# A change to a kernel

A Trainium2 kernel in Tile. Each change is traced through the code before it is run; then its result is given, and at the end why.

## The inputs

From the reference program:

~~~python
D_MODEL = 1024
BATCH = 1
SEQ = 1024
DEPTH = 2
MIX_WIDTH = D_MODEL
A_WIDTH = MIX_WIDTH // 2
B_WIDTH = MIX_WIDTH - A_WIDTH
A_HEADS = 4
A_V_HEAD = A_WIDTH // A_HEADS
A_QK_HEAD = A_V_HEAD // 2
B_HEAD = 64
B_Q_HEADS = B_WIDTH // B_HEAD
B_KV_HEADS = 2
B_REP = B_Q_HEADS // B_KV_HEADS
GRID_W = 64
ROPE_THETA = 10000.0
NUM_BUCKETS = 32
MAX_DISTANCE = 128
Q_BLOCK = 128
EPS = 1e-6
SPLIT_SIZES = [A_WIDTH, A_WIDTH, A_WIDTH, A_WIDTH,
               B_WIDTH, B_KV_HEADS * B_HEAD, B_KV_HEADS * B_HEAD, B_WIDTH]
IN_COLS = sum(SPLIT_SIZES)
SPLIT_POINTS = [int(v) for v in np.cumsum(SPLIT_SIZES)[:-1]]
kernel_name = "hymba_diffattn_gqa_axialrope_encoder"
_drawn_inputs = setup_inputs
def setup_inputs(seed: int = 0) -> dict:
    key = jax.random.key(seed)
    ks = jax.random.split(key, 10)
    f32 = jnp.float32
    x = jax.random.normal(ks[0], (BATCH, SEQ, D_MODEL), f32)
    rel_bias = 0.5 * jax.random.normal(ks[1], (NUM_BUCKETS, A_HEADS), f32)
    pre_norm_g = 1.0 + 0.05 * jax.random.normal(ks[2], (DEPTH, D_MODEL), f32)
    w_in = jax.random.normal(ks[3], (DEPTH, D_MODEL, IN_COLS), f32) * D_MODEL ** -0.5
    diff_lambda = 0.1 * jax.random.normal(ks[4], (DEPTH, 4, A_QK_HEAD), f32)
    diff_subln_g = 1.0 + 0.05 * jax.random.normal(ks[5], (DEPTH, A_V_HEAD), f32)
    q_norm_g = 1.0 + 0.05 * jax.random.normal(ks[6], (DEPTH, B_HEAD), f32)
    k_norm_g = 1.0 + 0.05 * jax.random.normal(ks[7], (DEPTH, B_HEAD), f32)
    w_out = jax.random.normal(ks[8], (DEPTH, MIX_WIDTH, D_MODEL), f32) * MIX_WIDTH ** -0.5
    post_norm_g = 1.0 + 0.05 * jax.random.normal(ks[9], (DEPTH, D_MODEL), f32)
    return {"x": x, "rel_bias": rel_bias, "pre_norm_g": pre_norm_g, "w_in": w_in,
            "diff_lambda": diff_lambda, "diff_subln_g": diff_subln_g,
            "q_norm_g": q_norm_g, "k_norm_g": k_norm_g, "w_out": w_out,
            "post_norm_g": post_norm_g}
def setup_inputs(seed=0):
    import zlib
    import numpy as np
    out = dict(_drawn_inputs(seed))
    spreads = {}
    factors = {'q_norm_g': 8.0, 'k_norm_g': 8.0}
    for name, (base, spread) in spreads.items():
        noise = np.random.default_rng([zlib.crc32(name.encode()), seed]).standard_normal(out[name].shape)
        drawn = base * np.exp(spread * noise) if base else spread * noise
        out[name] = __import__('jax').numpy.asarray(drawn.astype(out[name].dtype))
    for name, factor in factors.items():
        out[name] = (out[name] * factor).astype(out[name].dtype)
    return out
~~~

## The kernel

This version passes the check below. Parts that the changes do not touch are left out, as marked.

~~~python
import math
from contextlib import ExitStack
import concourse.bass as bass
import concourse.tile as tile
from concourse import mybir
from concourse.masks import make_identity
from concourse._compat import with_exitstack
F32 = mybir.dt.float32
F32R = mybir.dt.float32r
AF = mybir.ActivationFunctionType
ALU = mybir.AluOpType
AX = mybir.AxisListType
PSUM = bass.MemoryType.PSUM
DRAM = bass.MemoryType.DRAM
P = 128
S = 1024
D = 1024
NT = 8
# ... lines 19 to 26 stand in the diff
C_AQ, C_AK, C_AV, C_AG, C_BQ, C_BK, C_BG = 0, 512, 1024, 1536, 2048, 2560, 2816
@with_exitstack
# ... lines 29 to 34 stand in the diff
    sb = pool("sb", bufs=1)
    sm = pool("sm", bufs=1)
    ps = pool("ps", bufs=1, space=PSUM)
    dr = pool("dr", bufs=1, space=DRAM)
    uid = [0]
    def nm(p):
        uid[0] += 1
        return f"{p}{uid[0]}"
    def h_tile(shape, dt=F32):
        return sb.tile(shape, dt, tag="h", name=nm("h"), bufs=10)
    def w_tile(shape, dt=F32R):
        return sb.tile(shape, dt, tag="w", name=nm("w"), bufs=8)
    def e_tile(shape=(P, 1024), dt=F32):
        return sb.tile(list(shape), dt, tag="e", name=nm("e"), bufs=6)
    def y_tile(shape=(P, D), dt=F32):
        return sb.tile(list(shape), dt, tag="y", name=nm("y"), bufs=8)
    def o_tile(shape=(P, 512)):
        return sb.tile(list(shape), F32, tag="o", name=nm("o"), bufs=2)
    def s_tile(n=1, tag="s", bufs=12):
        return sm.tile([P, n], F32, tag=f"{tag}{n}", name=nm("s"), bufs=bufs)
    def ps_s(shape=(P, 1024), dt=F32):
        return ps.tile(list(shape), dt, tag="S", name=nm("pS"), bufs=2)
    def ps_t(shape=(P, 512), dt=F32):
        return ps.tile(list(shape), dt, tag="T", name=nm("pT"), bufs=2)
    def ps_o():
        return ps.tile([P, 512], F32, tag="O", name=nm("pO"), bufs=2)
    def d_tile(shape, name):
        return dr.tile(shape, F32, tag=name, name=name)
    def f(t):
        return t.bitcast(F32)
    def bcast_row(row, n):
        return row.broadcast_to([P, n])
# ... lines 67 to 99 stand in the diff
        per = 2048 // n
        for k0 in range(0, NK, per):
            raw = h_tile([P, per, n])
            hi = w_tile([P, per, n])
            lo = w_tile([P, per, n])
            step = per // 2
            for q in range(2):
                r0 = (k0 + q * step) * P
# ... lines 108 to 122 stand in the diff
            a, b = k // 4, k % 4
            mm3(dst, h[0][a][:, b, c0:c0 + P], h[1][a][:, b, c0:c0 + P], w[0][k], w[1][k], k)
    def mm_col(dst, h, w, cb):
        cs = slice(cb * P, cb * P + P)
        for k in range(NK):
            a, b = k // 4, k % 4
            mm3(dst, w[0][k][:, cs], w[1][k][:, cs], h[0][a][:, b, :], h[1][a][:, b, :], k)
    rep_d = d_tile([4, P, 2048], "rep_d")
    def build_bias_rows():
        rbT = s_tile(4, "rbT", 1)
        nc.sync.dma_start(rbT[:32], rel_bias)
        line_d = d_tile([4, 2048], "line_d")
        for j in range(2):
            oh = e_tile()
            nc.sync.dma_start(oh[:32], onehot[:, j * 1024:j * 1024 + 1024])
# ... lines 138 to 146 stand in the diff
    def prep(l):
        lam_init = 0.8 - 0.6 * math.exp(-0.3 * l)
        gsub = cst.tile([P, P], F32, tag="gsub", name=f"gsub{l}")
        neglam = cst.tile([P, 1], F32, tag="neglam", name=f"neglam{l}")
        tabs = h_tile([P, 4, NT, 64])
        dl = o_tile((P, 4, 64))
        nc.sync.dma_start(dl, diff_lambda[l:l + 1].broadcast_to([P, 4, 64]))
# ... lines 154 to 166 stand in the diff
            g = cst.tile([P, 64], F32, tag="ng", name=nm("ng"))
            gs = cst.tile([P, 64], F32, tag="ngs", name=nm("ngs"))
# ... lines 169 to 178 stand in the diff
    def first_weights(l):
        return load_w(w_in[l], C_BK, 256), load_w(w_in[l], C_BQ)
    def layer(l, hT, w_kv, w_q, tabs, gsub, neglam):
        last = l == DEPTH - 1
        lam_init = 0.8 - 0.6 * math.exp(-0.3 * l)
        wl = w_in[l]
        aq_d = d_tile([4, 64, 4, 1024], f"aq_d{l}")
        ak_d = d_tile([4, 2, P, S], f"ak_d{l}")
        av_d = d_tile([4, P, 2, NT, P], f"av_d{l}")
        bq_d = d_tile([4, P, 4, 512], f"bq_d{l}")
        bk_d = d_tile([P, 2, 2, S], f"bk_d{l}")
        bv_d = d_tile([P, 2, NT, P], f"bv_d{l}")
        ys = [None] * NT
        def gate_post(t, gi, src):
# ... lines 193 to 219 stand in the diff
            kk = e_tile((P, 2, 64))
# ... lines 221 to 229 stand in the diff
            def later():
# ... lines 231 to 255 stand in the diff
                                      f(sq_).rearrange("p (h j) c -> p h j c", j=2)[:, :, j, :])
            return later
        def av_post(t, src):
            sv = e_tile((P, 2, 512), F32R)
            split(sv[:, 0, :], sv[:, 1, :], src)
            for hl in range(2):
                nc.sync.dma_start(av_d[:, :, hl, t, :].rearrange("h p c -> p h c"),
                                  f(sv)[:, hl, :].rearrange("p (h c) -> p h c", c=P))
        queue = []
        def tok_chunk(w, post, n=512, tiles=range(NT), delay=2):
            for j, t in enumerate(tiles):
                pt = ps_o() if j % 2 else ps_s((P, 512))
                mm_tok(pt[:, :n], hT, t, w)
                while len(queue) >= delay:
                    queue.pop(0)()
                more = post(t, pt[:, :n])
                if more:
                    queue.append(more)
        def col_chunk(w, scale, store):
            for cb in range(4):
                pt = ps_s()
                for th in range(2):
                    mm_col(pt[:, th * 512:th * 512 + 512], hT[th], w, cb)
                    if queue and (cb or th):
# ... lines 280 to 287 stand in the diff
            for i in range(2):
                for c in range(2):
                    nc.sync.dma_start(dst[:, :, 2 * i + c, :],
                                      parts[i][c * 64:c * 64 + 64].rearrange("d (t k) -> d t k", k=P))
        def store_k(h, parts):
            for i in range(2):
                nc.sync.dma_start(ak_d[h, i], parts[i])
        lo4, hi4 = range(4), range(4, 8)
        tok_chunk(w_kv, bkv_post, 256, lo4, KD)
        tok_chunk(w_q, bq_post, 512, lo4, QD)
        tok_chunk(w_kv, bkv_post, 256, hi4, KD)
# ... lines 299 to 349 stand in the diff
            q = h_tile([P, 1536], F32R)
            for half in range(2):
                nc.sync.dma_start(f(q)[half * 64:half * 64 + 64, :1024], aq_d[h, :, g, :])
            nc.sync.dma_start(f(q)[:, 1024:], bq_d[h, :, g, :])
            return q
        def load_ak(h):
            K = h_tile([P, 2, S], F32R)
            for i in range(2):
                nc.sync.dma_start(f(K)[i * 64:i * 64 + 64], ak_d[h, i].rearrange("(c p) t -> p c t", p=64))
            T5 = h_tile([P, 1920])
            rows_h = rep_d[h]
            nc.sync.dma_start(T5, bass.AP(tensor=rows_h.tensor, offset=rows_h.offset + 127,
                                          ap=[[2047, P], [1, 1920]]))
            return K, T5
        def load_av(h):
            V = h_tile([P, 2, NT, P], F32R)
            nc.sync.dma_start(f(V), av_d[h])
            return V
        def load_bk(kv):
# ... lines 369 to 508 stand in the diff
            g_pre = e_tile()
            nc.sync.dma_start(g_pre, bcast_row(pre_norm_g[l + 1:l + 2, :], D))
        def mm_out(dst, yT, w):
            for k in range(NK):
                mm3(dst, yT[0][:, k, :], yT[1][:, k, :], w[0][k], w[1][k], k)
        def y_transposed(t):
            if t == NT - 1:
                yT = [e_tile((P, NK, P), F32R) for _ in range(2)]
            else:
                both = h_tile([P, 2, NK, P], F32R)
                yT = [both[:, i] for i in range(2)]
            for kh in range(2):
# ... lines 521 to 527 stand in the diff
        yTs = [y_transposed(0)]
        yn = [None] * NT
        ss = [[None] * NT for _ in range(2)]
        def out_half(nh, t, pY):
            if nh == 0:
# ... lines 533 to 549 stand in the diff
                nc.sync.dma_start(x1_d[rows, :], yn[t])
                prenorm_a(yn[t], g_pre, yn[t], xt)
        w = load_w(w_out[l], 0)
        for t in range(NT):
            pY = ps_o()
            mm_out(pY, yTs[t], w)
            if t + 1 < NT:
                yTs.append(y_transposed(t + 1))
            out_half(0, t, pY)
        w = load_w(w_out[l], 512)
        nxt = None
        if not last:
            nxt = (*first_weights(l + 1), *prep(l + 1))
        hN = []
        for t in range(NT):
            pY = ps_o()
            mm_out(pY, yTs[t], w)
            out_half(1, t, pY)
            finish(t)
            if not last:
                if t in (3, 6):
                    hN.append(new_h(t // 4))
                for u in {3: range(4), 6: (4, 5, 6), 7: (7,)}.get(t, ()):
                    prenorm_b(u, yn[u], hN[-1])
        return hN, nxt
    hT = [new_h(0), new_h(1)]
    given = None
    for t in range(NT):
        xt = y_tile()
        nc.sync.dma_start(xt, x[0, t * P:(t + 1) * P, :])
        if t == 0:
            g0 = e_tile()
            nc.sync.dma_start(g0, bcast_row(pre_norm_g[0:1, :], D))
        if t == 1:
            first = first_weights(0)
        if t == 4:
            given = (*first, *prep(0))
            build_bias_rows()
        ht = e_tile()
        prenorm_a(xt, g0, ht, ht)
        prenorm_b(t, ht, hT[t // 4])
    for l in range(DEPTH):
        hT, given = layer(l, hT, *given)
def _constants():
    import numpy as np
    rel = np.arange(2047) - 1023
    n = np.abs(rel)
    large = 8 + (np.log(np.maximum(n, 1).astype(np.float32) / np.float32(8))
                 / np.float32(math.log(16)) * np.float32(8)).astype(np.int32)
    bucket = np.where(rel > 0, 16, 0) + np.where(n < 8, n, np.minimum(large, 15))
    onehot = np.zeros((32, 2048), np.float32)
    onehot[bucket, np.arange(2047)] = 1.0
    inv = np.float32(10000.0) ** (-np.arange(0, 32, 2, dtype=np.float32) / np.float32(32))
    tok = np.arange(S)
    ang = np.concatenate([(tok // 64).astype(np.float32)[:, None] * inv,
                          (tok % 64).astype(np.float32)[:, None] * inv], axis=1)
    cos, sin = np.cos(ang), np.sin(ang)
    c2 = np.repeat(cos, 2, axis=1)
    s2 = np.stack([-sin, sin], axis=-1).reshape(S, 64)
    rope = np.stack([c2, s2]).reshape(2, NT, P, 64).transpose(2, 0, 1, 3)
    return onehot, np.ascontiguousarray(rope.astype(np.float32))
_INS = ['x', 'rel_bias', 'pre_norm_g', 'w_in', 'diff_lambda', 'diff_subln_g', 'q_norm_g', 'k_norm_g',
        'w_out', 'post_norm_g']
_OUTS = [((1, 1024, 1024), 'float32')]
def kernel(**inputs):
# ... lines 615 to 617 left out
    from concourse import mybir as _mybir
    from concourse.bass_utils import run_bass_kernel_spmd as _run
# ... lines 620 to 624 left out
    arrays, args = {}, []
    for name, a in named.items():
        arrays[f"in_{name}_dram"] = a
        args.append(nc.dram_tensor(f"in_{name}_dram", a.shape, _mybir.dt.from_np(a.dtype), kind="ExternalInput").ap())
    for i, (shape, dtype) in enumerate(_OUTS):
        dt = _mybir.dt.from_np(_np.dtype(dtype))
        args.append(nc.dram_tensor(f"out_{i}_dram", shape, dt, kind="ExternalOutput").ap())
    with _tile.TileContext(nc) as tc:
        hybrid_encoder(tc, *args)
    r = _run(nc, [arrays], core_ids=[0])
    got = tuple(r.results[0][f"out_{i}_dram"] for i in range(len(_OUTS)))
    return got[0]
~~~

## The check

Each version is built for the chip and then run in the instruction-level simulator with its race detector on. The run must end, and the outputs must be finite and agree with the reference within bounds. A version can fail by a data race, a semaphore race, a deadlock, NaN or inf, wrong values, a read of memory that it has not written, or a refusal by the build. The simulator fills memory that was never written with NaN and refuses most reads of bytes that still belong to an earlier tile. Tile gives a tile its slot at its first write; tiles of one tag take their slots in the order in which the code first writes them, while other ready work may be reordered; a deadlock over slots is found when the kernel is built.

## Change 1, to the kernel above

~~~diff
--- before.py
+++ after.py
@@ -19,8 +19,10 @@
 NK = 8
 DEPTH = 2
 EPS = 1e-6
-TD = 3
-PH = ()
+AD = 3
+BD = 2
+CD = 1
+PH = None
 YD = 2
 QD = 3
 KD = 3
@@ -29,6 +31,19 @@
 def hybrid_encoder(ctx, tc, x, rel_bias, pre_norm_g, w_in, diff_lambda, diff_subln_g,
                    q_norm_g, k_norm_g, w_out, post_norm_g, onehot, rope, out):
     nc = tc.nc
+    inorder = []
+    class Engine:
+        def __init__(self, eng):
+            self.eng = eng
+        def __getattr__(self, name):
+            fn = getattr(self.eng, name)
+            def call(*args, **kw):
+                ins = fn(*args, **kw)
+                if self.eng in inorder:
+                    tc.keep_in_program_order(ins)
+                return ins
+            return call
+    pe, dve, act, gps = Engine(nc.tensor), Engine(nc.vector), Engine(nc.scalar), Engine(nc.gpsimd)
     def pool(name, **kw):
         return ctx.enter_context(tc.tile_pool(name=name, **kw))
     cst = pool("cst", bufs=1)
@@ -67,33 +82,33 @@
     ident_w = e_tile((P, P))
     make_identity(nc, ident_w)
     identr = cst.tile([P, P], F32R, tag="identr", name="identr")
-    nc.vector.tensor_copy(identr, ident_w)
+    dve.tensor_copy(identr, ident_w)
     ident = f(identr)
     mhalf = cst.tile([P, 16], F32, tag="mhalf", name="mhalf")
-    nc.gpsimd.memset(mhalf, -0.5)
+    gps.memset(mhalf, -0.5)
     x1_d = d_tile([S, D], "x1_d")
     def rpow(dst, src, scale, eps):
         n = src.shape[-1]
-        nc.vector.tensor_scalar(dst, src, scale, eps, ALU.mult, ALU.add)
-        nc.gpsimd.tensor_tensor(dst, dst, mhalf[:, :n], ALU.pow)
+        dve.tensor_scalar(dst, src, scale, eps, ALU.mult, ALU.add)
+        gps.tensor_tensor(dst, dst, mhalf[:, :n], ALU.pow)
     def split(hi, lo, src):
-        nc.scalar.copy(hi, src)
-        nc.vector.tensor_tensor(lo, src, f(hi), ALU.subtract)
+        act.copy(hi, src)
+        dve.tensor_tensor(lo, src, f(hi), ALU.subtract)
     def new_h(th):
         return [[h_tile([P, 4, 512], F32R) for _ in range(2)] for _ in range(2)]
     def prenorm_a(xt, g, ht, junk):
         ss = s_tile()
-        nc.scalar.activation(junk, xt, AF.Square, accum_out=ss)
+        act.activation(junk, xt, AF.Square, accum_out=ss)
         rs = s_tile()
         rpow(rs, ss, 1.0 / D, EPS)
-        nc.vector.scalar_tensor_tensor(ht, xt, rs, g, ALU.mult, ALU.mult)
+        dve.scalar_tensor_tensor(ht, xt, rs, g, ALU.mult, ALU.mult)
     def prenorm_b(t, ht, hT):
         c0 = (t % 4) * P
         for kh in range(2):
             pT = ps_t((P, 4, P))
             for i in range(4):
                 k = kh * 4 + i
-                nc.tensor.transpose(pT[:, i, :], ht[:, k * P:(k + 1) * P], ident)
+                pe.transpose(pT[:, i, :], ht[:, k * P:(k + 1) * P], ident)
             split(hT[0][kh][:, :, c0:c0 + P], hT[1][kh][:, :, c0:c0 + P], pT)
     def load_w(src, c0, n=512):
         his, los = [], []
@@ -108,15 +123,15 @@
                 sl = slice(q * step, q * step + step)
                 nc.sync.dma_start(raw[:, sl, :],
                                   src[r0:r0 + step * P, c0:c0 + n].rearrange("(k p) c -> p k c", p=P))
-                nc.scalar.copy(hi[:, sl, :], raw[:, sl, :])
-                nc.gpsimd.tensor_tensor(lo[:, sl, :], raw[:, sl, :], f(hi[:, sl, :]), ALU.subtract)
+                act.copy(hi[:, sl, :], raw[:, sl, :])
+                gps.tensor_tensor(lo[:, sl, :], raw[:, sl, :], f(hi[:, sl, :]), ALU.subtract)
             his += [hi[:, i, :] for i in range(per)]
             los += [lo[:, i, :] for i in range(per)]
         return his, los
     def mm3(dst, xh, xl, wh, wl, k):
-        nc.tensor.matmul(dst, xh, wh, start=(k == 0), stop=False)
-        nc.tensor.matmul(dst, xh, wl, start=False, stop=False)
-        nc.tensor.matmul(dst, xl, wh, start=False, stop=(k == NK - 1))
+        pe.matmul(dst, xh, wh, start=(k == 0), stop=False)
+        pe.matmul(dst, xh, wl, start=False, stop=False)
+        pe.matmul(dst, xl, wh, start=False, stop=(k == NK - 1))
     def mm_tok(dst, hT, t, w):
         h, c0 = hT[t // 4], (t % 4) * P
         for k in range(NK):
@@ -138,9 +153,9 @@
             pl = ps_s()
             for i in range(2):
                 c = i * 512
-                nc.tensor.matmul(pl[:4, c:c + 512], rbT[:32], oh[:32, c:c + 512], start=True, stop=True)
+                pe.matmul(pl[:4, c:c + 512], rbT[:32], oh[:32, c:c + 512], start=True, stop=True)
             lt = e_tile()
-            nc.vector.tensor_scalar(lt[:4], pl[:4], -1.0, None, ALU.mult)
+            dve.tensor_scalar(lt[:4], pl[:4], -1.0, None, ALU.mult)
             nc.sync.dma_start(line_d[:, j * 1024:j * 1024 + 1024], lt[:4])
         for h in range(4):
             nc.sync.dma_start(rep_d[h], line_d[h:h + 1, :].broadcast_to([P, 2048]))
@@ -154,13 +169,13 @@
         lp = s_tile(2, "lp", 1)
         junk = o_tile((P, 64))
         for j in range(2):
-            nc.vector.tensor_tensor(junk, dl[:, 2 * j, :], dl[:, 2 * j + 1, :], ALU.mult)
-            nc.vector.tensor_reduce(out=lp[:, j:j + 1], in_=junk, axis=AX.X, op=ALU.add)
-        nc.scalar.activation(lp, lp, AF.Exp)
-        nc.vector.tensor_tensor(neglam, lp[:, 1:2], lp[:, 0:1], ALU.subtract)
-        nc.vector.tensor_scalar(neglam, neglam, 1.0, -lam_init, ALU.mult, ALU.add)
+            dve.tensor_tensor(junk, dl[:, 2 * j, :], dl[:, 2 * j + 1, :], ALU.mult)
+            dve.tensor_reduce(out=lp[:, j:j + 1], in_=junk, axis=AX.X, op=ALU.add)
+        act.activation(lp, lp, AF.Exp)
+        dve.tensor_tensor(neglam, lp[:, 1:2], lp[:, 0:1], ALU.subtract)
+        dve.tensor_scalar(neglam, neglam, 1.0, -lam_init, ALU.mult, ALU.add)
         nc.sync.dma_start(gsub, bcast_row(diff_subln_g[l:l + 1, :], P))
-        nc.vector.tensor_scalar(gsub, gsub, 1.0 - lam_init, None, ALU.mult)
+        dve.tensor_scalar(gsub, gsub, 1.0 - lam_init, None, ALU.mult)
         cs_t = e_tile((P, 2, NT, 64))
         nc.sync.dma_start(cs_t, rope)
         for j, gsrc in enumerate((q_norm_g, k_norm_g)):
@@ -169,10 +184,10 @@
             nc.sync.dma_start(g, bcast_row(gsrc[l:l + 1, :], 64))
             g2 = g.rearrange("p (i two) -> p i two", two=2)
             gs2 = gs.rearrange("p (i two) -> p i two", two=2)
-            nc.vector.tensor_copy(gs2[:, :, 0:1], g2[:, :, 1:2])
-            nc.vector.tensor_copy(gs2[:, :, 1:2], g2[:, :, 0:1])
+            dve.tensor_copy(gs2[:, :, 0:1], g2[:, :, 1:2])
+            dve.tensor_copy(gs2[:, :, 1:2], g2[:, :, 0:1])
             for i, gg in ((0, g), (1, gs)):
-                nc.vector.tensor_tensor(tabs[:, 2 * j + i], cs_t[:, i],
+                dve.tensor_tensor(tabs[:, 2 * j + i], cs_t[:, i],
                                         gg.rearrange("p (o c) -> p o c", o=1).broadcast_to([P, NT, 64]),
                                         ALU.mult)
         return tabs, gsub, neglam
@@ -193,27 +208,27 @@
             if ys[t] is None:
                 ys[t] = y_tile()
             dst = ys[t][:, gi * 512:gi * 512 + 512]
-            nc.scalar.activation(dst, src, AF.Silu)
+            act.activation(dst, src, AF.Silu)
             if gi == 0:
                 d4 = dst.rearrange("p (h c) -> p h c", c=P)
                 g4 = gsub.rearrange("p (o c) -> p o c", o=1).broadcast_to([P, 4, P])
-                nc.vector.tensor_tensor(d4, d4, g4, ALU.mult)
+                dve.tensor_tensor(d4, d4, g4, ALU.mult)
         def rope_norm(src, t, nh, tab, eps, scale, dst):
             sq = e_tile((P, nh, 64))
-            nc.scalar.activation(sq, src, AF.Square)
+            act.activation(sq, src, AF.Square)
             ms = s_tile(nh, "ms", 3)
-            nc.vector.tensor_reduce(out=ms, in_=sq, axis=AX.X, op=ALU.add)
+            dve.tensor_reduce(out=ms, in_=sq, axis=AX.X, op=ALU.add)
             ta = tabs[:, tab, t:t + 1, :].broadcast_to([P, nh, 64])
             tb = tabs[:, tab + 1, t:t + 1, :].broadcast_to([P, nh, 64])
-            nc.vector.tensor_tensor(dst, src, ta, ALU.mult)
+            dve.tensor_tensor(dst, src, ta, ALU.mult)
             s4 = src.rearrange("p h (i two) -> p h i two", two=2)
             q4 = sq.rearrange("p h (i two) -> p h i two", two=2)
             b4 = tb.rearrange("p h (i two) -> p h i two", two=2)
             for a in range(2):
-                nc.vector.tensor_tensor(q4[:, :, :, a], s4[:, :, :, 1 - a], b4[:, :, :, a], ALU.mult)
-            nc.vector.tensor_tensor(dst, dst, sq, ALU.add)
+                dve.tensor_tensor(q4[:, :, :, a], s4[:, :, :, 1 - a], b4[:, :, :, a], ALU.mult)
+            dve.tensor_tensor(dst, dst, sq, ALU.add)
             rpow(ms, ms, scale, eps)
-            nc.vector.tensor_tensor(dst, dst, ms.rearrange("p (h o) -> p h o", o=1).broadcast_to([P, nh, 64]),
+            dve.tensor_tensor(dst, dst, ms.rearrange("p (h o) -> p h o", o=1).broadcast_to([P, nh, 64]),
                                     ALU.mult)
         def bkv_post(t, src):
             kv = src.rearrange("p (h c) -> p h c", c=64)
@@ -221,9 +236,9 @@
             rope_norm(kv[:, 0:2], t, 2, 2, EPS, 1.0 / 64, kk)
             st = y_tile((P, 2, 2, 2, 64), F32R)
             for dup in range(2):
-                nc.scalar.copy(st[:, :, 0, dup, :], kk)
+                act.copy(st[:, :, 0, dup, :], kk)
             for dup in range(2):
-                nc.vector.tensor_tensor(st[:, :, 1, dup, :], kk, f(st[:, :, 0, 0, :]), ALU.subtract)
+                dve.tensor_tensor(st[:, :, 1, dup, :], kk, f(st[:, :, 0, 0, :]), ALU.subtract)
             sv = e_tile((P, 2, 2, 64), F32R)
             split(sv[:, :, 0, :], sv[:, :, 1, :], kv[:, 2:4])
             nc.sync.dma_start(bv_d[:, :, t, :], f(sv).rearrange("p h a c -> p h (a c)"))
@@ -231,25 +246,25 @@
                 pk = ps_t((P, 4, P), F32R)
                 for hh in range(2):
                     for hl in range(2):
-                        nc.tensor.transpose(pk[:, hh * 2 + hl, :],
+                        pe.transpose(pk[:, hh * 2 + hl, :],
                                             st[:, hh, hl].rearrange("p a c -> p (a c)"), identr)
                 sk = y_tile((P, 4, P), F32R)
-                nc.scalar.copy(sk, f(pk))
+                act.copy(sk, f(pk))
                 nc.sync.dma_start(bk_d[:, :, :, t * P:(t + 1) * P].rearrange("p a b c -> p (a b) c"), f(sk))
             return later
         def bq_post(t, src):
             qq = e_tile((P, 8, 64))
             rope_norm(src.rearrange("p (h c) -> p h c", c=64), t, 8, 0, 64 * EPS, 1.0, qq)
             st = y_tile((P, 8, 2, 64), F32R)
-            nc.scalar.copy(st[:, :, 0, :], qq)
-            nc.gpsimd.tensor_tensor(st[:, :, 1, :], qq, f(st[:, :, 0, :]), ALU.subtract)
+            act.copy(st[:, :, 0, :], qq)
+            gps.tensor_tensor(st[:, :, 1, :], qq, f(st[:, :, 0, :]), ALU.subtract)
             def later():
                 sq_ = y_tile((P, 8, P), F32R)
                 for hh in range(2):
                     pq = ps_t((P, 4, P), F32R)
                     for i in range(4):
-                        nc.tensor.transpose(pq[:, i, :], st[:, hh * 4 + i].rearrange("p a c -> p (a c)"), identr)
-                    nc.scalar.copy(sq_[:, hh * 4:hh * 4 + 4, :], f(pq))
+                        pe.transpose(pq[:, i, :], st[:, hh * 4 + i].rearrange("p a c -> p (a c)"), identr)
+                    act.copy(sq_[:, hh * 4:hh * 4 + 4, :], f(pq))
                 c0 = (t % 2) * P
                 for j in range(2):
                     nc.sync.dma_start(bq_d[:, :, t // 2, j * 256 + c0:j * 256 + c0 + P].rearrange("h p c -> p h c"),
@@ -280,8 +295,8 @@
                         queue.pop(0)()
                 hi = e_tile(dt=F32R)
                 lo = e_tile(dt=F32R)
-                nc.scalar.activation(hi, pt, AF.Copy, scale=scale)
-                nc.vector.scalar_tensor_tensor(lo, pt, scale, f(hi), ALU.mult, ALU.subtract)
+                act.activation(hi, pt, AF.Copy, scale=scale)
+                dve.scalar_tensor_tensor(lo, pt, scale, f(hi), ALU.mult, ALU.subtract)
                 store(cb, (f(hi), f(lo)))
         def store_q(h, parts):
             dst = aq_d[h].rearrange("d g (t x k) -> d (g t) x k", t=2, x=4)
@@ -299,51 +314,195 @@
         tok_chunk(w_q, bq_post, 512, hi4, QD)
         col_chunk(load_w(wl, C_AQ), -0.125, store_q)
         col_chunk(load_w(wl, C_AK), 1.0, store_k)
+        inorder[:] = [nc.tensor]
         tok_chunk(load_w(wl, C_AV), av_post)
         tok_chunk(load_w(wl, C_AG), lambda t, s: gate_post(t, 0, s))
         tok_chunk(load_w(wl, C_BG), lambda t, s: gate_post(t, 1, s))
-        av_parts, trans, late = [], [], []
-        def tick():
-            for i, (n, fn) in enumerate(late):
-                late[i] = (n - 1, fn)
-            while late and late[0][0] <= 0:
-                late.pop(0)[1]()
-        def step(unit, out=None):
-            more = unit()
-            tick()
-            ready = bool(av_parts)
-            while len(trans) >= TD:
-                trans.pop(0)()
-            if ready:
-                av_parts.pop(0)()
-            def run():
-                more()
-                if out:
-                    av_parts.extend(out)
-            trans.append(run)
-        def flush():
-            while trans or av_parts or late:
-                tick()
-                if trans:
-                    trans.pop(0)()
-                if av_parts:
-                    av_parts.pop(0)()
-        def transpose_probs(e, aT, qi, pool_halves=()):
+        now = [0]
+        trans, parts, later_q = [], [], []
+        def after(delay, fn):
+            later_q.append((now[0] + delay, fn))
+        def run_later():
+            due = [fn for n, fn in later_q if n <= now[0]]
+            later_q[:] = [(n, fn) for n, fn in later_q if n > now[0]]
+            for fn in due:
+                fn()
+        def transpose_unit(e, aT, qi, pool_half):
             c0 = qi * P
+            rest = []
             for kh in range(2):
                 pT = ps_t((P, 4, P))
                 for i in range(4):
                     k = kh * 4 + i
-                    nc.tensor.transpose(pT[:, i, :], e[:, k * P:(k + 1) * P], ident)
+                    pe.transpose(pT[:, i, :], e[:, k * P:(k + 1) * P], ident)
                 hi = aT[0][:, kh * 4:kh * 4 + 4, c0:c0 + P]
                 lo = aT[1][:, kh * 4:kh * 4 + 4, c0:c0 + P]
-                if kh in pool_halves:
+                if kh == pool_half:
                     full = e[:, kh * 512:kh * 512 + 512].rearrange("p (k c) -> p k c", c=P)
-                    nc.scalar.copy(full, pT)
-                    nc.vector.tensor_copy(hi, full)
-                    nc.gpsimd.tensor_tensor(lo, full, f(hi), ALU.subtract)
+                    act.copy(full, pT)
+                    def fin(hi=hi, lo=lo, full=full):
+                        dve.tensor_copy(hi, full)
+                        gps.tensor_tensor(lo, full, f(hi), ALU.subtract)
                 else:
-                    split(hi, lo, pT)
+                    act.copy(hi, pT)
+                    def fin(hi=hi, lo=lo, pT=pT):
+                        dve.tensor_tensor(lo, pT, f(hi), ALU.subtract)
+                rest.append(fin)
+            return rest
+        def tick(item, nxt):
+            rest = []
+            if trans and trans[0][0] <= now[0]:
+                rest = trans.pop(0)[1]()
+            if item:
+                item[0]()
+            if nxt:
+                nxt()
+            if parts:
+                parts.pop(0)()
+            if item:
+                item[1]()
+            for fn in rest:
+                fn()
+            run_later()
+            now[0] += 1
+        def a_items(q, K, T5, t, qi, aT, r0, out):
+            bias = T5[:, 896 - P * t:896 - P * t + 1024]
+            es = [None, None]
+            sums = s_tile(2, "asum", 4)
+            items = []
+            for c in range(2):
+                def scores(c=c, box=[]):
+                    pS = ps_s()
+                    for i in range(2):
+                        x0 = qi * 512 + i * 256 + c * P
+                        for kh in range(2):
+                            n = slice(kh * 512, kh * 512 + 512)
+                            pe.matmul(pS[:, n], q[:, x0:x0 + P], K[:, c, n], start=(i == 0), stop=(i == 1))
+                    return pS
+                def reduce(pS, c=c):
+                    es[c] = e_tile()
+                    m = s_tile()
+                    dve.tensor_tensor_reduce(out=es[c], in0=pS, in1=bias, op0=ALU.add, op1=ALU.min,
+                                             scale=1.0, scalar=3.0e38, accum_out=m)
+                    return m
+                def expo(pS, m, c=c):
+                    act.activation(es[c], es[c], AF.Exp, bias=m, scale=-1.0, accum_out=sums[:, c:c + 1])
+                    if c == 1:
+                        after(CD, combine)
+                items.append((scores, reduce, expo))
+            def combine():
+                rec = s_tile(2, "arec", 4)
+                dve.reciprocal(rec, sums)
+                cc = s_tile()
+                dve.scalar_tensor_tensor(cc, sums[:, 0:1], neglam, rec[:, 1:2], ALU.mult, ALU.mult)
+                dve.tensor_copy(r0[:, qi:qi + 1], rec[:, 0:1])
+                a, b = es
+                gps.tensor_scalar(b, b, cc, 0.0, ALU.mult, ALU.add)
+                gps.tensor_tensor(a, a, b, ALU.add)
+                def go():
+                    rest = transpose_unit(a, aT, qi, None)
+                    if out:
+                        parts.extend(out)
+                    return rest
+                trans.append((now[0] + AD, go))
+            return items
+        def a_out(h, g, V, aT, r0):
+            box = []
+            def part(i):
+                if i == 0:
+                    box.append(ps_o())
+                pO = box[0][:, 0:256]
+                for k in (2 * i, 2 * i + 1):
+                    pe.matmul(pO, V[:, 0, k, :], aT[0][:, k, :], start=(k == 0), stop=False)
+                    pe.matmul(pO, V[:, 0, k, :], aT[1][:, k, :], start=False, stop=False)
+                    pe.matmul(pO, V[:, 1, k, :], aT[0][:, k, :], start=False, stop=(k == NK - 1))
+                if i == 3:
+                    after(1, lambda: finish(box[0]))
+            def finish(pO):
+                oT = o_tile((P, 256))
+                act.copy(oT, pO[:, 0:256])
+                p4 = pO[:, 256:512].rearrange("p (q c) -> p q c", c=P)
+                def norm():
+                    for qi in range(2):
+                        pe.transpose(p4[:, qi, :], oT[:, qi * P:(qi + 1) * P], ident)
+                    ms = s_tile(2, "oms", 3)
+                    for qi in range(2):
+                        act.activation(oT[:, :P], p4[:, qi, :], AF.Square, accum_out=ms[:, qi:qi + 1])
+                    fr = s_tile(2, "ofr", 3)
+                    def power():
+                        dve.tensor_tensor(fr, r0, r0, ALU.mult)
+                        dve.tensor_tensor(ms, ms, fr, ALU.mult)
+                        dve.tensor_scalar(ms, ms, 1.0 / P, EPS, ALU.mult, ALU.add)
+                        gps.tensor_tensor(ms, ms, mhalf[:, :2], ALU.pow)
+                        def write():
+                            dve.tensor_tensor(fr, ms, r0, ALU.mult)
+                            for qi in range(2):
+                                yv = ys[g * 2 + qi][:, h * P:(h + 1) * P]
+                                dve.scalar_tensor_tensor(yv, p4[:, qi, :], fr[:, qi:qi + 1], yv, ALU.mult, ALU.mult)
+                        after(YD, write)
+                    after(1, power)
+                after(1, norm)
+            return [lambda i=i: part(i) for i in range(4)]
+        def b_items(q, K, j, qi, bT, sr, out):
+            es = []
+            def scores():
+                pS = ps_s()
+                x0 = 1024 + j * 256 + qi * P
+                for i in range(2):
+                    for kh in range(2):
+                        n = slice(kh * 512, kh * 512 + 512)
+                        pe.matmul(pS[:, n], q[:, x0:x0 + P], K[:, i, n], start=(i == 0), stop=(i == 1))
+                return pS
+            def reduce(pS):
+                m = s_tile()
+                dve.tensor_reduce(out=m, in_=pS, axis=AX.X, op=ALU.max, negate=True)
+                return m
+            def expo(pS, m):
+                e = e_tile()
+                act.activation(e, pS, AF.Exp, bias=m, scale=1.0, accum_out=sr[:, j * 2 + qi:j * 2 + qi + 1])
+                def go():
+                    rest = transpose_unit(e, bT[j], qi, PH)
+                    if out:
+                        parts.extend(out)
+                    return rest
+                trans.append((now[0] + BD, go))
+            return [(scores, reduce, expo)]
+        def b_out(hp, g, BV, bT, sr):
+            kv = hp // 2
+            box = []
+            def part(j, i):
+                if not box:
+                    box.extend([ps_o(), o_tile((P, 256))])
+                pO = box[0][:, j * 256:j * 256 + 256]
+                for k in range(4 * i, 4 * i + 4):
+                    pe.matmul(pO, BV[:, kv, k, :], bT[j][0][:, k, :], start=(k == 0), stop=False)
+                    pe.matmul(pO, BV[:, kv, k, :], bT[j][1][:, k, :], start=False, stop=(k == NK - 1))
+                if i == 1:
+                    after(1, lambda: finish(j, *box))
+            def finish(j, pO, oT):
+                mine = slice(j * 64, j * 64 + 64)
+                other = slice(64 - j * 64, 128 - j * 64)
+                cols = slice(j * 256, j * 256 + 256)
+                act.copy(oT[mine], pO[other, cols])
+                def add():
+                    dve.tensor_tensor(oT[mine], oT[mine], pO[mine, cols], ALU.add)
+                    if j == 1:
+                        after(1, write)
+                after(1, add)
+                def write():
+                    dve.reciprocal(sr, sr)
+                    p4 = pO[:, 0:256].rearrange("p (q c) -> p q c", c=P)
+                    for qi in range(2):
+                        pe.transpose(p4[:, qi, :], oT[:, qi * P:(qi + 1) * P], ident)
+                    def store():
+                        for qi in range(2):
+                            for jj in range(2):
+                                c0 = 512 + hp * P + jj * 64
+                                yv = ys[g * 2 + qi][:, c0:c0 + 64]
+                                dve.scalar_tensor_tensor(yv, p4[:, qi, jj * 64:jj * 64 + 64],
+                                                         sr[:, jj * 2 + qi:jj * 2 + qi + 1], yv, ALU.mult, ALU.mult)
+                    after(1, store)
+            return [[lambda j=j, i=i: part(j, i) for i in range(2)] for j in range(2)]
         def new_probs():
             return [w_tile([P, NK, 256]) for _ in range(2)]
         def load_q(h, g):
@@ -369,140 +528,55 @@
             K = h_tile([P, 2, S], F32R)
             nc.sync.dma_start(f(K), bk_d[:, kv])
             return K
-        def a_unit(q, K, T5, t, qi, aT, r0):
-            bias = T5[:, 896 - P * t:896 - P * t + 1024]
-            es = []
-            sums = s_tile(2, "asum", 4)
-            for c in range(2):
-                pS = ps_s()
-                for i in range(2):
-                    x0 = qi * 512 + i * 256 + c * P
-                    for kh in range(2):
-                        n = slice(kh * 512, kh * 512 + 512)
-                        nc.tensor.matmul(pS[:, n], q[:, x0:x0 + P], K[:, c, n], start=(i == 0), stop=(i == 1))
-                e = e_tile()
-                m = s_tile()
-                nc.vector.tensor_tensor_reduce(out=e, in0=pS, in1=bias, op0=ALU.add, op1=ALU.min,
-                                               scale=1.0, scalar=3.0e38, accum_out=m)
-                nc.scalar.activation(e, e, AF.Exp, bias=m, scale=-1.0, accum_out=sums[:, c:c + 1])
-                es.append(e)
-            rec = s_tile(2, "arec", 4)
-            nc.vector.reciprocal(rec, sums)
-            cc = s_tile()
-            nc.vector.scalar_tensor_tensor(cc, sums[:, 0:1], neglam, rec[:, 1:2], ALU.mult, ALU.mult)
-            nc.vector.tensor_copy(r0[:, qi:qi + 1], rec[:, 0:1])
-            a, b = es
-            nc.gpsimd.tensor_scalar(b, b, cc, 0.0, ALU.mult, ALU.add)
-            nc.gpsimd.tensor_tensor(a, a, b, ALU.add)
-            return lambda: transpose_probs(a, aT, qi)
-        def a_out(h, g, V, aT, r0):
-            box = []
-            def part(i):
-                if i == 0:
-                    box.append(ps_o())
-                pO = box[0][:, 0:256]
-                for k in range(4 * i, 4 * i + 4):
-                    nc.tensor.matmul(pO, V[:, 0, k, :], aT[0][:, k, :], start=(k == 0), stop=False)
-                    nc.tensor.matmul(pO, V[:, 0, k, :], aT[1][:, k, :], start=False, stop=False)
-                    nc.tensor.matmul(pO, V[:, 1, k, :], aT[0][:, k, :], start=False, stop=(k == NK - 1))
-                if i == 1:
-                    finish(box[0])
-            def finish(pO):
-                oT = o_tile((P, 256))
-                nc.scalar.copy(oT, pO[:, 0:256])
-                p4 = pO[:, 256:512].rearrange("p (q c) -> p q c", c=P)
-                for qi in range(2):
-                    nc.tensor.transpose(p4[:, qi, :], oT[:, qi * P:(qi + 1) * P], ident)
-                ms = s_tile(2, "oms", 3)
-                for qi in range(2):
-                    nc.scalar.activation(oT[:, :P], p4[:, qi, :], AF.Square, accum_out=ms[:, qi:qi + 1])
-                fr = s_tile(2, "ofr", 3)
-                nc.vector.tensor_tensor(fr, r0, r0, ALU.mult)
-                nc.vector.tensor_tensor(ms, ms, fr, ALU.mult)
-                nc.vector.tensor_scalar(ms, ms, 1.0 / P, EPS, ALU.mult, ALU.add)
-                nc.gpsimd.tensor_tensor(ms, ms, mhalf[:, :2], ALU.pow)
-                def write():
-                    nc.vector.tensor_tensor(fr, ms, r0, ALU.mult)
-                    for qi in range(2):
-                        yv = ys[g * 2 + qi][:, h * P:(h + 1) * P]
-                        nc.vector.scalar_tensor_tensor(yv, p4[:, qi, :], fr[:, qi:qi + 1], yv, ALU.mult, ALU.mult)
-                late.append((YD, write))
-            return [lambda i=i: part(i) for i in range(2)]
-        def b_unit(q, K, j, qi, aT, sr):
-            pS = ps_s()
-            x0 = 1024 + j * 256 + qi * P
-            for kh in range(2):
-                n = slice(kh * 512, kh * 512 + 512)
-                nc.tensor.matmul(pS[:, n], q[:, x0:x0 + P], K[:, 0, n], start=True, stop=False)
-                nc.tensor.matmul(pS[:, n], q[:, x0:x0 + P], K[:, 1, n], start=False, stop=True)
-            m = s_tile()
-            nc.vector.tensor_reduce(out=m, in_=pS, axis=AX.X, op=ALU.max, negate=True)
-            e = e_tile()
-            nc.scalar.activation(e, pS, AF.Exp, bias=m, scale=1.0, accum_out=sr[:, j * 2 + qi:j * 2 + qi + 1])
-            return lambda: transpose_probs(e, aT, qi, PH)
-        def b_out(hp, g, BV, aTs, sr):
-            kv = hp // 2
-            box = []
-            def part(j, i):
-                if not box:
-                    box.extend([ps_o(), o_tile((P, 256))])
-                pO = box[0][:, j * 256:j * 256 + 256]
-                for k in range(4 * i, 4 * i + 4):
-                    nc.tensor.matmul(pO, BV[:, kv, k, :], aTs[j][0][:, k, :], start=(k == 0), stop=False)
-                    nc.tensor.matmul(pO, BV[:, kv, k, :], aTs[j][1][:, k, :], start=False, stop=(k == NK - 1))
-                if i == 1:
-                    finish(j, *box)
-            def finish(j, pO, oT):
-                mine = slice(j * 64, j * 64 + 64)
-                other = slice(64 - j * 64, 128 - j * 64)
-                cols = slice(j * 256, j * 256 + 256)
-                nc.scalar.copy(oT[mine], pO[other, cols])
-                nc.vector.tensor_tensor(oT[mine], oT[mine], pO[mine, cols], ALU.add)
-                if j == 0:
-                    return
-                nc.vector.reciprocal(sr, sr)
-                p4 = pO[:, 0:256].rearrange("p (q c) -> p q c", c=P)
-                for qi in range(2):
-                    nc.tensor.transpose(p4[:, qi, :], oT[:, qi * P:(qi + 1) * P], ident)
-                for qi in range(2):
-                    for jj in range(2):
-                        c0 = 512 + hp * P + jj * 64
-                        yv = ys[g * 2 + qi][:, c0:c0 + 64]
-                        nc.vector.scalar_tensor_tensor(yv, p4[:, qi, jj * 64:jj * 64 + 64],
-                                                       sr[:, jj * 2 + qi:jj * 2 + qi + 1], yv, ALU.mult, ALU.mult)
-            return [[lambda j=j, i=i: part(j, i) for i in range(2)] for j in range(2)]
-        q_next = load_q(0, 0)
-        ak_next = load_ak(0)
-        BK = load_bk(0)
-        BV = None
-        for h in range(4):
-            KA, T5 = ak_next
-            VA = load_av(h)
-            if h == 0:
-                BV = h_tile([P, 2, NT, P], F32R)
-                nc.sync.dma_start(f(BV), bv_d)
-            if h == 2:
-                BK = load_bk(1)
-            for g in range(4):
-                q = q_next
-                if (h, g) != (3, 3):
-                    q_next = load_q(h + (g + 1) // 4, (g + 1) % 4)
-                if g == 0 and h < 3:
-                    ak_next = load_ak(h + 1)
-                aT = new_probs()
-                bT = [None, None]
-                r0 = s_tile(2, "r0", 4)
-                sr = s_tile(4, "sr", 4)
-                a_parts = a_out(h, g, VA, aT, r0)
-                b_parts = b_out(h, g, BV, bT, sr)
-                step(lambda: a_unit(q, KA, T5, g * 2, 0, aT, r0))
-                for j in range(2):
-                    bT[j] = new_probs()
-                    for qi in range(2):
-                        step(lambda: b_unit(q, BK, j, qi, bT[j], sr), b_parts[j] if qi else None)
-                    if j == 0:
-                        step(lambda: a_unit(q, KA, T5, g * 2 + 1, 1, aT, r0), a_parts)
-        flush()
+        state = {"q": load_q(0, 0), "ak": load_ak(0), "bk": load_bk(0)}
+        def all_items():
+            for h in range(4):
+                KA, T5 = state["ak"]
+                VA = load_av(h)
+                if h == 0:
+                    state["bv"] = h_tile([P, 2, NT, P], F32R)
+                    nc.sync.dma_start(f(state["bv"]), bv_d)
+                if h == 2:
+                    state["bk"] = load_bk(1)
+                BK, BV = state["bk"], state["bv"]
+                for g in range(4):
+                    q = state["q"]
+                    if (h, g) != (3, 3):
+                        state["q"] = load_q(h + (g + 1) // 4, (g + 1) % 4)
+                    if g == 0 and h < 3:
+                        state["ak"] = load_ak(h + 1)
+                    aT = new_probs()
+                    bT = [None, None]
+                    r0 = s_tile(2, "r0", 4)
+                    sr = s_tile(4, "sr", 4)
+                    a_parts = a_out(h, g, VA, aT, r0)
+                    b_parts = b_out(h, g, BV, bT, sr)
+                    yield from a_items(q, KA, T5, g * 2, 0, aT, r0, None)
+                    for j in range(2):
+                        bT[j] = new_probs()
+                        for qi in range(2):
+                            yield from b_items(q, BK, j, qi, bT, sr, b_parts[j] if qi else None)
+                        if j == 0:
+                            yield from a_items(q, KA, T5, g * 2 + 1, 1, aT, r0, a_parts)
+        inorder[:] = []
+        stream = all_items()
+        ahead = next(stream)
+        held = ahead[0]()
+        while ahead:
+            cur, pS = ahead, held
+            ahead = next(stream, None)
+            got = []
+            def reduce():
+                got.append(cur[1](pS))
+            def expo():
+                cur[2](pS, got[0])
+            def scores():
+                got.append(ahead[0]())
+            tick((reduce, expo), scores if ahead else None)
+            held = got[1] if ahead else None
+        while trans or parts or later_q:
+            tick(None, None)
+        inorder[:] = []
         g_post = e_tile()
         nc.sync.dma_start(g_post, bcast_row(post_norm_g[l:l + 1, :], D))
         if not last:
@@ -521,7 +595,7 @@
                 pT = ps_t((P, 4, P))
                 for i in range(4):
                     k = kh * 4 + i
-                    nc.tensor.transpose(pT[:, i, :], ys[t][:, k * P:(k + 1) * P], ident)
+                    pe.transpose(pT[:, i, :], ys[t][:, k * P:(k + 1) * P], ident)
                 sl = slice(kh * 4, kh * 4 + 4)
                 split(yT[0][:, sl, :], yT[1][:, sl, :], pT)
             return yT
@@ -533,17 +607,17 @@
                 yn[t] = y_tile()
             j = o_tile()
             ss[nh][t] = s_tile(1, "oss", 12)
-            nc.scalar.activation(j, pY, AF.Square, accum_out=ss[nh][t])
-            nc.scalar.copy(yn[t][:, nh * 512:nh * 512 + 512], pY)
+            act.activation(j, pY, AF.Square, accum_out=ss[nh][t])
+            act.copy(yn[t][:, nh * 512:nh * 512 + 512], pY)
         def finish(t):
             rows = slice(t * P, (t + 1) * P)
             xt = e_tile()
             nc.sync.dma_start(xt, x[0, rows, :] if l == 0 else x1_d[rows, :])
             rs = s_tile()
-            nc.vector.tensor_tensor(rs, ss[0][t], ss[1][t], ALU.add)
+            dve.tensor_tensor(rs, ss[0][t], ss[1][t], ALU.add)
             rpow(rs, rs, 1.0 / D, EPS)
-            nc.vector.scalar_tensor_tensor(yn[t], yn[t], rs, g_post, ALU.mult, ALU.mult)
-            nc.vector.tensor_tensor(yn[t], yn[t], xt, ALU.add)
+            dve.scalar_tensor_tensor(yn[t], yn[t], rs, g_post, ALU.mult, ALU.mult)
+            dve.tensor_tensor(yn[t], yn[t], xt, ALU.add)
             if last:
                 nc.sync.dma_start(out[0, rows, :], yn[t])
             else:
~~~

### Trace

1. Hunks in order.
- Constants: `TD` goes; `AD = 3`, `BD = 2`, `CD = 1` arrive; `PH` becomes `None`.
- `Engine` wraps four engines and adds `tc.keep_in_program_order(ins)` while `self.eng in inorder`.
- Setup, norms, `split`, `load_w`, `mm3`, bias rows, `prep`, `rope_norm`, the post functions and `col_chunk`: `nc.x` becomes `pe`, `dve`, `act` or `gps`, same operands.
- Attention: `step`/`flush` become `tick` with the queues `trans`, `parts`, `later_q`. `transpose_unit` writes `hi` at once and returns the `lo` writes as closures. `a_out` has four parts with a delayed finish; `b_out` has a delayed finish. Tags S, T, O, e, o, w, s.
- The driver loop runs a generator one item ahead. `inorder[:]` is set to `[nc.tensor]` before the AV chunk and cleared before the stream.
- The output phase changes names only.

2. Does the wrapper alter operands? `call` passes `*args, **kw` through and returns the instruction. The set-up hunks keep outputs, inputs and engine. GpSimd operands stay in SBUF: `mhalf`, `raw`, `lo`, and `full`, which is a slice of `e`. None is in PSUM, which the Trainium skill's PSUM page forbids to GpSimd. What `keep_in_program_order` does inside is not printed.

3. When is order kept? `inorder[:] = [nc.tensor]` covers the AV, AG and BG chunks. Then `inorder[:] = []` stands before `stream = all_items()`, so no attention instruction is pinned. Could the pinned chunks block? Their matmuls use `ps_o` or `ps_s` tiles, two slots each, read by a post on Scalar or Vector that needs no later matmul. The queue is drained before this: at most 3 entries remain after the BQ chunks, and `col_chunk` offers 7 pops per call. No cycle shows there.

4. Schedule of the first group, with tick number n = `now[0]`. Items are: 0 a0c0, 1 a0c1, 2 b00, 3 b01, 4 a1c0, 5 a1c1, 6 b10, 7 b11. At tick 1, `after(CD, combine)` is due at 2. At tick 2, `expo` of b00 appends to `trans` with time 2+2 = 4; then `run_later` runs `combine`, which appends a0 with time 2+3 = 5. Tick 3 appends b01 with time 5. Tick 6 appends b10 (8), then a1 (9); tick 7 appends b11 (9). One pop per tick gives b00 at 4, a0 at 5, b01 at 6, b10 at 8, a1 at 9, b11 at 10.

5. What does `go` do at tick 6 for b01? `rest = transpose_unit(e, bT[j], qi, PH)` with j = 0, qi = 1. `PH` is `None`, so `kh == pool_half` is false for both halves. The printed else branch writes `act.copy(hi, pT)` and only defines `fin`, which holds `dve.tensor_tensor(lo, pT, f(hi), ALU.subtract)`. Then `parts.extend(out)` adds `part(0, 0)` and `part(0, 1)`, since `out` is `b_parts[0]` when qi = 1.

6. Is there a gap between the extend and the pop? In `tick`, after `rest = trans.pop(0)[1]()`, come `item[0]()`, `nxt()`, then `if parts: parts.pop(0)()`, then `item[1]()`, and only then `for fn in rest: fn()`. At tick 6 `parts` was empty, as no earlier `go` had a non-empty `out`: b00 passes `None` and a0 passes `None`. So `part(0, 0)` runs in the same tick, ahead of both `fin` calls.

7. Which bytes does it read? For k = 0..3: `pe.matmul(pO, BV[:, kv, k, :], bT[j][1][:, k, :], ...)`, all 256 columns of the lo tile. Columns 0..127 were written by the `rest` of tick 4. Columns 128..255 at k = 0..3 are written by b01's first `fin`, which the code reaches after this matmul. Could the scheduler put that write first? Dependencies follow the order in which the instructions are issued in code: the matmul precedes the write, so the write becomes a write-after-read successor and is held behind the matmul. Reordering cannot repair it; it fixes the wrong order.

8. What lies in those bytes? `new_probs` uses `w_tile([P, NK, 256])`, 8 KiB per partition in tag `w` with 8 slots. `load_w` has filled the slots of that tag many times before, four tiles of `[P, 4, 512]` per 512-column load. The new lo tile took its slot at its first write, at tick 4, and half its columns are still unwritten. The read therefore meets bytes of an earlier weight tile, or bytes never written by this tile.

9. The same question for the A side. At tick 9 `parts` is empty again, since the two b parts ran at ticks 6 and 7. `go` for a1 extends with four parts and `part(0)` runs at once, reading `aT[1][:, k, :]` for k = 0, 1. Columns 128..255 there await the `fin` of tick 9. A second occurrence of the same fault. For b11 at tick 10 the queue still holds a parts, so its parts run at 13 and 14, after their lo writes. At tick 14 the second group's b parts queue behind `part(1, 1)`, so that place is sound; tick 17 repeats the tick 9 case.

10. Can a slot deadlock stop the build before this read matters? Tag O has two slots. First writes fall at tick 6 (b), 9 (a), 15 (next b), 17 (next a). The first a accumulator ends with Vector's `write` at 17; the first b accumulator ends with `store` at 18. At tick 15 both are live in code order, but the a one needs only work already issued on the tensor engine plus Vector and GpSimd work, which may move ahead. At tick 17 the next a tile waits for the first b tile, whose transposes in `write` come later in that tick. With the tensor engine pinned that would be a cycle; step 3 shows it is not pinned, so those ready transposes may go first.

11. Other tags. S holds the current and the next score tile, two of two. T holds two `pT`, both read by `rest` within the tick. Tag e: the seventh tile, at tick 6, finds a slot, since a0c1 was last read in `combine` at tick 2. Tag o: the first b tile lasts from 8 to 17 and the a tile from 13 to 14, so the next b tile at 17 finds a slot. Tag w peaks at 6 of 8. No certain cycle is found.

12. Weighing. The read at tick 6 is ahead of its producer in code on every schedule, and nothing else writes those columns of that tile. Slot deadlocks are only a residual risk, through the O tag. NaN or wrong values would need the simulator to let the read through, but it refuses bytes still owned by an earlier tile. The forecast is a refused read of unwritten lo-half bytes in `b_out`'s `part(0, 0)`.

Verdict before the run: it reads memory that it has not written, or goes out of bounds (chance of passing: 4 in 100).

### Result

The version read memory that it had not written, or went out of bounds.

~~~text
RuntimeError: Attempt to read data for sbuf tensor w325_2488 (id: 242) accessed memory that's potentially conflicting with
  - w271_1977 (line 61, id: 206)
~~~

## Trying a fix

Step 7 found this read, and step 9 its twin. In the message, w325_2488 is the `new_probs` tile being read; w271_1977, with line 61 and id 206, is an earlier tag `w` tile. Running `rest` before the parts pop supplies the missing writes at both places.

~~~diff
--- before.py
+++ after.py
@@ -358,10 +358,10 @@
             if nxt:
                 nxt()
+            for fn in rest:
+                fn()
             if parts:
                 parts.pop(0)()
             if item:
                 item[1]()
-            for fn in rest:
-                fn()
             run_later()
             now[0] += 1
~~~

Every lo write now precedes any part that a `go` of the same tick releases, so the matmul becomes its dependent. Parts keep their ticks: tag `w` still peaks at 6 of 8, and the tag `O` lifetimes, which the build already accepted, do not change. The two `pT` tiles are read earlier within the tick. A second fault behind the refused read, in the delayed finishes, is the remaining risk and looks small. Chance of passing: 87 in 100.

The patched version passed the check.

The run confirms the reorder and the build's acceptance of its slot use; the patched version was not run on a chip. The patch cures the fault at both printed places, `b_out` and `a_out`, because each part now follows the `fin` calls of its tick. It gives up only the place that a part already queued, and the `expo` of the tick, had ahead of those writes in code; the delayed `lo` writes and the queues stay.

## Why change 1 failed

The deciding rule is that a dependency follows the order in which the code issues instructions: a write issued after a read is held behind it and cannot feed it. The check supplies the other half, by refusing bytes that still belong to an earlier tile.

Before the change, `split` issued both writes inside `transpose_probs`, `run` extended `av_parts` only after `more()`, and `step` took `ready` before running `trans`.

By the code a run on the chip would give wrong values too: stale weights would enter the probability product (not run).

The trace in hindsight. The forecast before the first run was right. Steps 5 to 7 decided it and hold: the extend comes in `go`, the pop comes before `rest`, and the dependency follows code order. Of the two possibilities in step 8, the message shows the first: the bytes still belonged to an earlier tile. The a-side repeat in step 9 follows from the same code but was not reached. The slot doubts of steps 10 and 11 came to nothing: the failing version got past the build, and the patched version passed with the same first-write ticks. Step 2 left `keep_in_program_order` unseen.

To carry over. When a software-pipelined rewrite returns some writes as closures to run later, check that consumers are issued only after those closures have run, and try the case of an empty queue, where a consumer starts in the same tick.
